# A change to a kernel

A Trainium2 kernel in raw Bass. Each change is traced through the code before it is run; then its result is given, and at the end why.

## The inputs

From the reference program:

~~~python
D_MODEL = 1024
BATCH = 1
SEQ = 128
DEPTH = 2
DEC_BATCH = 1
DEC_SEQ = 256
PAST_LEN = 128
GRID_W = 64
MIX_W = D_MODEL // 4
N_BRANCH = 4
MLSTM_HEADS = 4
MLSTM_DK = MIX_W // MLSTM_HEADS
MLSTM_DV = MIX_W // MLSTM_HEADS
NA_HEADS = 4
NA_HEAD_DIM = MIX_W // NA_HEADS
NA_WIN_R = 8
NA_WIN_C = 16
DIFF_HEADS = 4
DIFF_V_DIM = MIX_W // DIFF_HEADS
DIFF_QK_DIM = DIFF_V_DIM // 2
SSM_HEADS = 4
SSM_HEAD_DIM = MIX_W // SSM_HEADS
SSM_GROUPS = 2
SSM_STATE = 64
SSM_CONV_K = 5
SSM_CONV_CH = MIX_W + 2 * SSM_GROUPS * SSM_STATE
CHUNK = 64
Q_BLOCK = 128
N_EXPERTS = 16
EXPERT_FF = 1024
CAPACITY_FACTOR = 2
ROPE_BASE = 10000.0
EPS = 1e-6
SPLITS = (MIX_W, MIX_W, MIX_W, MIX_W, 4 * MLSTM_HEADS, MIX_W, MIX_W, MIX_W, MIX_W, MIX_W, MIX_W, MIX_W, SSM_CONV_CH, 2 * SSM_HEADS, N_BRANCH * D_MODEL)
IN_COLS = sum(SPLITS)
kernel_name = 'hybrid_diffusion_mlstm_na_diff_ssd_ec_step'
~~~

The reference program's inputs, by name, type and shape:

~~~text
x_prompt: float32 [1, 128, 1024]
x_sample: float32 [1, 256, 1024]
cache_na_k: float32 [1, 2, 128, 4, 64]
cache_na_v: float32 [1, 2, 128, 4, 64]
cache_diff_k: float32 [1, 2, 128, 4, 64]
cache_diff_v: float32 [1, 2, 128, 4, 64]
state_mlstm_C: float32 [1, 2, 2, 4, 64, 64]
state_mlstm_n: float32 [1, 2, 2, 4, 64]
state_mlstm_m: float32 [1, 2, 2, 4]
state_ssm: float32 [1, 2, 2, 4, 64, 64]
c: float32 [1, 1024]
c_ctx: float32 [1024]
norm1_w: float32 [2, 1024]
norm2_w: float32 [2, 1024]
w_ada: float32 [2, 1024, 6144]
b_ada: float32 [2, 6144]
w_in: float32 [2, 1024, 7448]
mlstm_gate_b: float32 [2, 2, 2, 4]
mlstm_norm_w: float32 [2, 256]
na_qnorm_w: float32 [2, 64]
na_knorm_w: float32 [2, 64]
na_rpb: float32 [2, 4, 15, 31]
diff_qnorm_w: float32 [2, 32]
diff_knorm_w: float32 [2, 32]
diff_lambda: float32 [2, 4, 32]
diff_norm_w: float32 [2, 64]
ssm_conv_w: float32 [2, 5, 512]
ssm_conv_b: float32 [2, 512]
ssm_dt_bias: float32 [2, 2, 4]
ssm_a_log: float32 [2, 2, 4]
ssm_d: float32 [2, 4]
ssm_norm_w: float32 [2, 256]
w_branch: float32 [2, 4, 256, 1024]
w_out: float32 [2, 1024, 1024]
w_router: float32 [2, 1024, 16]
w_gate: float32 [2, 16, 1024, 1024]
w_up: float32 [2, 16, 1024, 1024]
w_down: float32 [2, 16, 1024, 1024]
~~~

## The kernel

This version passes the check below. Parts that the changes do not touch are left out, as marked.

~~~python
import math
from contextlib import ExitStack
import numpy as np
import concourse.bass as bass
from concourse import mybir
F32 = mybir.dt.float32
F32R = mybir.dt.float32r
I32 = mybir.dt.int32
ALU = mybir.AluOpType
ACT = mybir.ActivationFunctionType
AX = mybir.AxisListType
D = 1024
KC = D // 128
L = 2
TT = 3
T = 128 * TT
NE = 16
IN_COLS = 7448
EPS = 1e-6
NEG = -1e30
RING = 4
# ... lines 22 to 43 left out
SEEN = ((((0, 0),), ((1, 128),), ((1, 256), (2, 384))), (((0, 0),), ((1, 128), (2, 256)), ((2, 384),)))
def constants():
# ... lines 46 to 68 left out
    qc = np.arange(128) % 64
    lo = np.clip(qc - 8, 0, 48)[:, None]
    kc = np.arange(64)[None, :]
    put("win", np.where((kc >= lo) & (kc < lo + 16), 0.0, NEG))
# ... lines 73 to 78 left out
    put("eps", EPS)
    put("mhalf", -0.5)
    return c
N_PROJ = 23
PROJ_TILES = ((C_MQ, 512, 4), (C_NQ, 512, 7), (C_XBC, 512, 11), (C_MV, 512, 14), (C_NV, 512, 17), (C_DK, 512, 20), (C_SZ, 256, 23))
JOB_SITES = (("xs", "g0"), ("nq", "g1"), ("na_in", "p0 g2"),
# ... lines 85 to 92 stand in the diff
JOBS = [({"g": "gate", "p": "part", "s": "sum"}[_w[0]], int(_w[1:])) for _part in JOB_ORDER for _w in _part.split()]
NJ = len(JOBS)
def _job_tiles():
    found = [("gate", 0, -1), ("gate", 1, -1), ("ada", 0, -1)]
    found += [("gate", i, JOBS.index(("gate", 4 * i - 5)) + 1) for i in range(2, 8)]
# ... lines 98 to 140 left out
Q_GATE, Q_BRANCH, Q_OUT, NQ = 26, 58, 66, 74
# ... lines 142 to 145 left out
        before = PROJ_TILES[i - 1][2] if i else 0
# ... lines 147 to 158 left out
    tiles = [t[:2] for t in JOB_TILES]
    for j in range(NJ):
        for _ in range(2):
# ... lines 162 to 188 left out
def trunk_program(nc, dr, outs):
    (y_prompt, y_sample, new_na_k, new_na_v, new_diff_k, new_diff_v, new_C, new_n, new_m, new_ssm) = outs
    with ExitStack() as ctx:
        def sb(name, shape):
            return ctx.enter_context(nc.sbuf_tensor(name, shape, F32))
        sem = {n: ctx.enter_context(nc.semaphore(n)) for n in SEMS}
        landed = [ctx.enter_context(nc.semaphore(f"landed{i}")) for i in range(SLOTS)]
        par_in = [ctx.enter_context(nc.semaphore(f"par_in{i}")) for i in range(3)]
        dve_step = ctx.enter_context(nc.semaphore("dve_step"))
        st_dma = {n: ctx.enter_context(nc.semaphore("st_" + n)) for n in ("k", "v", "C", "m", "ssm", "y")}
        spilled = [ctx.enter_context(nc.semaphore(f"spilled{i}")) for i in range(8)]
        gate_in = [ctx.enter_context(nc.semaphore(f"gate_in{i}")) for i in range(4)]
        x_store = nc.dram_tensor("x_store", (L, 128, KC * T), F32, kind="Internal").ap()
        spill = nc.dram_tensor("gates_spill", (L, 8, 128, 3, T), F32, kind="Internal").ap()
        PS = ctx.enter_context(nc.psum_tensor("banks", [128, 8, 512], F32))
# ... lines 204 to 210 left out
        def rounded(v):
            return bass.AP(as_fp32r[v.tensor.name], v.offset, v.ap)
# ... lines 213 to 229 left out
        def RP(name):
            o, w = ROW[name]
            return rowp[:, o:o + w]
# ... lines 233 to 250 left out
        V1 = t([TT, 4, 65])
        MO = t([TT, 256])
        NAQK = t([TT, 512])
# ... lines 254 to 256 left out
        DQK = t([TT, 512])
# ... lines 258 to 260 left out
        QKT = t([4, T])
        XS = t([4, T])
        base_ctx = t.at[0]
        KRAW = t([2, 256])
# ... lines 265 to 267 left out
        t.at[0] = end_ctx
# ... lines 269 to 273 left out
        BM = t([2, 4, 256])
# ... lines 275 to 277 left out
        ED = t([4, 384])
        EDf = ED.rearrange("p a b -> p (a b)")
        XTM = t([TT, 256])
        C0 = t([2, 2, 130])
        H0 = t([256])
        ROWS = t([3, T])
        TM = t([3, T])
        KW = ROWS[:, 1:3, :].rearrange("p a b -> p (a b)")[:, 0:512].rearrange("p (a b c) -> p a b c", a=2, b=4)
        BTM = ROWS[:, 1:3, :].rearrange("p a b -> p (a b)")[:, 512:640]
        base_gates = t.at[0]
        GATES = t([8, T])
        end_mix = t.at[0]
        r = region(base_nv, base_nv + 2 * 768)
        XDT = r([2, TT, 4, 64])
        r = region(base_ctx, end_ctx)
        NUM = r([2 * TT, 4, 65])
        r = region(base_cw, end_cw)
        W1 = r([1536])
        W2 = r([1536])
        WX = work[:, base_cw:base_cw + 2304]
        r = region(base_pr, end_pr)
        PM = r([8, 512])
# ... lines 300 to 304 left out
        r.at[0] = 0
        MIX = r([8, T])
        TMPB = r([4, T])
        GT = [WX[:, 0:1152], WX[:, 1152:2304], r([1152]), r([1152])]
        GT = [v.rearrange("p (a b) -> p a b", a=3) for v in GT]
        RSTD = W2[:, 0:T]
        QF = QKT.rearrange("p a b -> p (a b)")
        CN_OUT = QF[:, 0:520].rearrange("p (a b c) -> p a b c", a=2, b=4)
        SS_OUT = QF[:, 520:1032].rearrange("p (a b) -> p a b", a=8)
        WSMH = GATES[:, 0:1, :].rearrange("p a b -> p (a b)")[:, 0:192].rearrange("p (a b) -> p a b", a=KC)
        GRAW = GATES[:, 1, :]
# ... lines 316 to 322 stand in the diff
        H2M = m([TT, D])
        H2MH = m([TT, D])
        SEL = m([TT, NE, 32])
        SELG = m([TT, NE, 32])
# ... lines 327 to 373 left out
        WS = st([16])
        EMT = st([TT, 8])
        SS = st([TT * 24])
        RS = st([TT * 24])
# ... lines 378 to 393 left out
        def over(ap, axis, n):
            v = ap.unsqueeze(axis)
            shape = list(v.shape)
            shape[axis] = n
            return v.broadcast_to(shape)
# ... lines 399 to 433 left out
        def _(sp):
            def load(key, w, c0=0, width=512):
                slot = LANDING[key][0]
                rows = w.shape[0] // 128
                dst = ring[:, slot, 0:rows * width].rearrange("p (k n) -> p k n", n=width)
# ... lines 439 to 447 left out
            def load_rows(l, i):
# ... lines 449 to 458 left out
                dst = ring[:, slot, :] if slot < RING else (SLOT4 if slot == 4 else SLOT6)
# ... lines 460 to 474 left out
            for l in range(L):
# ... lines 476 to 491 left out
                for h in range(4):
                    for qr in range(4):
                        off = l * 4 * 465 + h * 465 + (7 - qr) * 31 - 48
                        src = bass.AP(dr["rpb_rev"].tensor, off, [[1, 64], [31, 4], [1, 64]])
                        dst = BM[64 * (qr % 2):64 * (qr % 2) + 64, qr // 2, h, :].rearrange("p (a b) -> p a b", a=4)
# ... lines 497 to 519 left out
                    sp.wait_ge(sem["bp_evac"], 8 * (l + 1))
# ... lines 521 to 539 left out
                    sp.wait_ge(sem["bp_evac"], 8 * (l + 1))
# ... lines 541 to 553 left out
            for g in range(6):
                h, t = g // 3, g % 3
                dst = y_prompt[0] if t == 0 else y_sample[0, 128 * (t - 1):128 * t, :]
# ... lines 557 to 560 left out
        def _(pool):
# ... lines 562 to 597 left out
                pool.wait_ge(sem["st_evac"], 3 * l + 2)
# ... lines 599 to 602 left out
                pool.wait_ge(sem["st_evac"], 3 * l + 3)
# ... lines 604 to 607 left out
                    pool.wait_ge(sem["mix_ready"], 8 * l + dc + 1)
# ... lines 609 to 619 left out
        def _(pe):
# ... lines 621 to 665 left out
            for l in range(L):
# ... lines 667 to 736 left out
                def job():
                    j = jobs[0]
                    jobs[0] += 1
                    kind, i = JOBS[j]
                    if j >= 2:
                        pe.wait_ge(sem["job_evac"], NJ * l + j - 1)
                    else:
                        pe.wait_ge(sem["proj_evac"], N_PROJ * l + (19, N_PROJ)[j])
                    if kind == "sum":
                        pe.wait_ge(sem["job_evac"], NJ * l + JOBS.index(("part", i)) + 1)
                        mm = ada_sum(job_bank(j), MPL(i))
                    elif kind == "part":
                        mm = ada_partial(job_bank(j), tile(("mix", l, 7 + [t_[:2] for t_ in JOB_TILES].index(("ada", i)))))
                    else:
                        hi, lo_ = next_quarter()[0]
                        for k in range(KC):
                            mm = three_passes(PS[:, job_bank(j), 0:T], (hi[:, k, :], lo_[:, k, :]), h_in(k), k == 0, k == KC - 1)
                    mm.then_inc(sem["job_out"], 1)
# ... lines 755 to 771 left out
                def na_scores(u):
# ... lines 773 to 779 left out
                    if t == "p":
                        lo = 64 * h
                        for c in range(2):
                            mm = pe.matmul(PS[:, b, c * 128:(c + 1) * 128], NAT[lo:lo + 64, c, 0:128], NAT[lo:lo + 64, 2 + c, 0:128], start=True, stop=True)
                    else:
                        lo, c = 64 * (h % 2), h // 2
# ... lines 786 to 832 left out
                def df_scores(u):
# ... lines 834 to 838 left out
                    for mp in range(2):
                        b = 2 + 2 * (u % 2) + mp
                        lo, c = 32 * ((2 * h + mp) % 4), (2 * h + mp) // 4
# ... lines 842 to 857 left out
                def df_out(u):
                    pe.wait_ge(sem["dpt_evac"], 12 * l + u + 1)
                    if u:
                        pe.wait_ge(sem["do_evac"], 12 * l + u)
                    t, h = dunits[u]
                    vs = [DV[:, 0, h * 64:h * 64 + 64]] if t == 0 else [DV[:, 1, h * 64:h * 64 + 64], DV[:, 2, h * 64:h * 64 + 64], VC[:, 1, h * 64:h * 64 + 64]]
                    for c, v in enumerate(vs):
                        mm = pe.matmul(PS[:, 7, 0:64], PTS[:, u % 2, c * 128:(c + 1) * 128], v, start=(c == 0), stop=(c == len(vs) - 1))
                    mm.then_inc(sem["do_out"], 1)
                for i in range(12):
                    df_scores(i)
                    for _ in range(DF_JOBS[i]):
                        job()
                    if i >= 1:
                        df_turn(i - 1)
                    if i >= 2:
                        df_out(i - 2)
                def scan_scores(kT, qT):
                    pe.matmul(PS[:, 2, 0:128], kT(0), qT(0, 1), start=True, stop=True)
                    pe.matmul(PS[:, 2, 128:384], kT(1), qT(1, 3), start=True, stop=True)
                    pe.matmul(PS[:, 3, 0:256], kT(2), qT(1, 3), start=True, stop=True).then_inc(sem["sT_out"], 1)
                def decay_row(kind, c):
                    h, d = c // 2, c % 2
                    if c >= 4:
                        pe.wait_ge(sem["e_ready"], 16 * l + 8 * kind + c - 3)
# ... lines 883 to 916 stand in the diff
                    mm.then_inc(sem["num_out"], 1)
                pe.wait_ge(sem["num_evac"], 9 * l + 4)
                for c in range(2):
# ... lines 920 to 965 stand in the diff
                pe.wait_ge(sem["num_evac"], 9 * (l + 1))
                for g in range(6):
                    t, half = g // 2, g % 2
                    srcs = (MO, NAQK) if half == 0 else (DQK, SZ)
# ... lines 970 to 972 left out
                job()
                pe.wait_ge(sem["brt_evac"], 6 * (l + 1))
                pe.wait_ge(sem["brt_lo"], 6 * (l + 1))
                for dc in range(8):
                    if dc == 1:
                        pe.wait_ge(sem["job_evac"], NJ * (l + 1))
                    if dc >= 2:
                        pe.wait_ge(sem["bp_evac"], 8 * l + dc - 1)
# ... lines 981 to 988 left out
                for dcs in ((0, 1), (2,), (3,), (4,), (5,), (6,), (7,)):
                    w = {dc: next_quarter()[0] for dc in dcs}
                    if dcs[0] in (0, 2):
                        pe.wait_ge(sem["bp_evac"], 8 * l + 7 + dcs[0] // 2)
# ... lines 993 to 1154 left out
        def _(act):
            def copy(dst, src, scale=1.0):
                return act.activation(dst, src, ACT.Copy, scale=scale)
# ... lines 1158 to 1193 left out
            for l in range(L):
                split = [0]
                def high_parts(until):
                    while split[0] < until:
                        q = split[0]
                        split[0] += 1
                        for i in tiles_begun(q):
                            slot, v = LANDING[("mix", l, i)]
                            act.wait_ge(landed[slot], v)
                        if q >= 4:
                            name, v = quarter_end(l, q - 4)
                            act.wait_ge(sem[name], v)
                        elif l:
                            act.wait_ge(sem["yd_out"], NE * l)
                        else:
                            act.wait_ge(sem["ada_part"], EARLY)
                        for w, hi in quarter(q):
                            ins = copy(rounded(hi), w)
                        ins.then_inc(sem["hi_ready"], 1)
# ... lines 1213 to 1263 left out
                act.activation(LAM[:, 0:2], LAM[:, 0:2], ACT.Exp).then_inc(sem["tm_exp"], 1)
                act.wait_ge(sem["ntr_out"], 4 * l + 1)
                copy(KCT, PS[:, 6, :].rearrange("p (a b) -> p a b", a=4)).then_inc(sem["ntr_evac"], 1)
                jobs = [0]
                def take_job(split=True):
                    j = jobs[0]
                    jobs[0] += 1
                    kind, i = JOBS[j]
                    act.wait_ge(sem["job_out"], NJ * l + j + 1)
                    if kind == "part":
                        ins = copy(MPL(i), PS[:, job_bank(j), :].rearrange("p (a b) -> p a b", a=2))
                    elif kind == "sum":
                        ins = copy(mod[:, 4 * (EARLY + i):4 * (EARLY + i) + 4, :], PS[:, job_bank(j), 0:8].rearrange("p (a b) -> p a b", a=4))
                    else:
                        if 8 <= i:
                            act.wait_ge(spilled[i % 8], 16 * (SPILLED // 8 * l + i // 8))
                        ins = act.activation(GATES[:, i % 8, :], PS[:, job_bank(j), 0:T], ACT.Tanh, scale=0.5)
                    ins.then_inc(sem["job_evac"], 1)
                    if j and JOBS[j - 1][0] == "gate" and JOBS[j - 1][1] < SPILLED:
                        g = JOBS[j - 1][1]
                        act.wait_ge(sem["job_evac"], NJ * l + j)
                        act.dma_start(spill[l, g % 8, :, g // 8, :], GATES[:, g % 8, :]).then_inc(spilled[g % 8], 16)
                    if split:
                        high_parts(AHEAD[j])
# ... lines 1288 to 1291 left out
                copy(BTM, PS[:, 5, 256:384]).then_inc(sem["xtr_evac"], 1)
                take_job()
                for i, b in enumerate((7, 4, 5)):
                    act.wait_ge(sem["ntr_out"], 4 * l + i + 2)
                    copy(NAT[:, :, i * 128:(i + 1) * 128], PS[:, b, :].rearrange("p (a b) -> p a b", a=4)).then_inc(sem["ntr_evac"], 1)
# ... lines 1297 to 1307 left out
                def na_turned(u):
                    act.wait_ge(sem["pt_out"], 10 * l + u + 1)
                    w = 256 if u < 2 else 384
                    copy(PTS[:, u % 2, 0:w], PS[:, 4 + u % 2, 0:w]).then_inc(sem["pt_evac"], 1)
# ... lines 1312 to 1321 left out
                for t in range(TT):
                    act.wait_ge(sem["dtr_out"], 3 * l + t + 1)
                    copy(NAT[:, :, t * 128:(t + 1) * 128], PS[:, 2 + t, :].rearrange("p (a b) -> p a b", a=4)).then_inc(sem["dtr_evac"], 1)
                def df_exp(u):
                    act.wait_ge(sem["d_max"], 12 * l + u + 1)
                    w = 128 if u < 4 else 384
                    for mp in range(2):
                        ins = act.activation(ED[:, 2 * (u % 2) + mp, 0:w], PS[:, 2 + 2 * (u % 2) + mp, 0:w], ACT.Exp,
                                             scale=32 ** -0.5, bias=DMX[:, u % 2, mp:mp + 1], accum_out=DSUM[:, u % 2, mp:mp + 1])
                    ins.then_inc(sem["d_exp"], 1)
                def df_turned(u):
                    act.wait_ge(sem["dpt_out"], 12 * l + u + 1)
                    w = 128 if u < 4 else 384
                    copy(PTS[:, u % 2, 0:w], PS[:, 6, 0:w]).then_inc(sem["dpt_evac"], 1)
                for i in range(13):
                    if i < 12:
                        df_exp(i)
                        for _ in range(DF_JOBS[i]):
                            take_job(False)
# ... lines 1341 to 1368 stand in the diff
                    act.wait_ge(sem["brt_out"], 6 * l + g + 1)
                    copy(rounded(BRT[:, 4 * half:4 * half + 4, t * 128:(t + 1) * 128]), PS[:, 2 + g, :].rearrange("p (a b) -> p a b", a=4)).then_inc(sem["brt_evac"], 1)
# ... lines 1371 to 1387 stand in the diff
                    act.wait_ge(sem["x1_ready"], 8 * l + k + 1)
                    squares(k)
                root(l, 1)
                if l < L - 1:
                    ada_early(l + 1, 0)
                modulate(l, 1)
                for t in range(TT):
                    act.wait_ge(sem["rt_max"], l + 1)
                    ins = act.activation(AFF[:, t, :], PS[:, 7, 16 * t:16 * t + 16], ACT.Exp, bias=RMX[:, t:t + 1], accum_out=RSUM[:, t:t + 1])
                ins.then_inc(sem["rt_exp"], 1)
                for g in range(6):
                    t, half = g // 2, g % 2
                    act.wait_ge(sem["h2t_out"], 6 * l + g + 1)
                    copy(rounded(H2MH[:, t, 512 * half:512 * half + 512]), PS[:, g, :])
                    copy(H2M[:, t, 512 * half:512 * half + 512], PS[:, g, :]).then_inc(sem["h2t_evac"], 1)
                if l < L - 1:
                    ada_early(l + 1, 2)
                for half in range(2):
                    act.wait_ge(sem["xf_out"], 2 * l + half + 1)
                    copy(XF[0:64, half, :], PS[0:64, half, :])
                    copy(XF[64:128, half, :], PS[0:64, 2 + half, :]).then_inc(sem["xf_evac"], 1)
# ... lines 1409 to 1420 left out
                def down_side(e):
# ... lines 1422 to 1425 left out
                    copy(HTT[:, e % 2, :, :], PS[:, 4, :].rearrange("p (a b) -> p a b", a=4)).then_inc(sem["ht_evac"], 1)
                def take_y(e):
# ... lines 1428 to 1435 left out
                    copy(YP[o:o + 32, eb, 512:1024], PS[96:128, b, :]).then_inc(sem["yd_evac"], 1)
                tanh_a(0)
                for q in range(16):
                    act.wait_ge(sem["xg_out"], 18 * l + 2 + q + 1)
                    copy(XG[:, q // 2, 2:NE, q % 2, :], PS[:, 4 + q % 4, 0:448].rearrange("p (a b) -> p a b", b=32)).then_inc(sem["xg_evac"], 1)
# ... lines 1441 to 1458 left out
            for g in range(6):
                h, t = g // 3, g % 3
                act.wait_ge(sem["yt_out"], g + 1)
                copy(YOUT[:, t, 512 * h:512 * h + 512], PS[:, (4, 5, 7, 0, 1, 2)[g], :]).then_inc(sem["yt_evac"], 1)
        @block.vector
        def _(dve):
            steps = [0]
            def step():
                steps[0] += 1
                return steps[0]
            TTo, TS, STT = dve.tensor_tensor, dve.tensor_scalar, dve.scalar_tensor_tensor
            def inverse_root(a, b, scratch):
                x, y, w_ = SS[:, a:b], RS[:, a:b], scratch[:, 0:b - a]
                TS(y.bitcast(I32), x.bitcast(I32), 1, None, ALU.logical_shift_right).then_inc(dve_step, 1)
                dve.wait_ge(dve_step, step())
                TS(y.bitcast(I32), y.bitcast(I32), -1, 0x5F3759DF, ALU.mult, ALU.add).then_inc(dve_step, 1)
                dve.wait_ge(dve_step, step())
                for _ in range(3):
                    STT(w_, y, -0.5, x, ALU.mult, ALU.mult).then_inc(dve_step, 1)
                    dve.wait_ge(dve_step, step())
                    TTo(w_, w_, y, ALU.mult).then_inc(dve_step, 1)
                    dve.wait_ge(dve_step, step())
                    STT(y, w_, 1.5, y, ALU.add, ALU.mult).then_inc(dve_step, 1)
                    dve.wait_ge(dve_step, step())
# ... lines 1483 to 1492 left out
            for l in range(L):
                lam_init = 0.8 - 0.6 * math.exp(-0.3 * l)
# ... lines 1495 to 1642 left out
                for t in range(2):
                    x4 = DQK[:, 1 + t, :].rearrange("p (g c) -> p g c", c=32)
                    cos = over(K("cos")[:, 32 * t:32 * t + 32], 1, 16)
                    TTo(W1[:, 512 * t:512 * t + 512].rearrange("p (g c) -> p g c", c=32), x4, cos, ALU.mult).then_inc(dve_step, 1)
# ... lines 1647 to 1658 left out
                TS(LAM[:, 3:4], LAM[:, 2:3], -lam_init, None, ALU.add).then_inc(sem["dfn_ready"], 1)
                dve.wait_ge(sem["dfn_ready"], l + 1)
                na_s = 64 ** -0.5
                def na_in(u):
# ... lines 1663 to 1666 left out
                    if u < 2:
                        TS(ED[:, 2 + i, 0:256], PS[:, 2 + i, 0:256], na_s, None, ALU.mult).then_inc(dve_step, 1)
# ... lines 1669 to 1671 left out
                    else:
                        t, h = (u - 2) // 4, (u - 2) % 4
                        TS(ED[:, 2 + i, 256:384], PS[:, 2 + i, 256:384], na_s, None, ALU.mult)
                        STT(ED[:, 2 + i, 0:256], PS[:, 2 + i, 0:256], na_s, BM[:, t, h, :], ALU.mult, ALU.add).then_inc(dve_step, 1)
                        dve.wait_ge(dve_step, step())
                        dve.tensor_reduce(SMX[:, i, 0:1], ED[:, 2 + i, :], AX.X, ALU.max, negate=True).then_inc(sem["s_read"], 1)
# ... lines 1678 to 1696 left out
                def df_max(u):
# ... lines 1698 to 1701 left out
                    dve.tensor_reduce(SMX[:, i, :], PS[:, 2 + 2 * i:4 + 2 * i, 0:w], AX.X, ALU.max, negate=True).then_inc(dve_step, 1)
                    dve.wait_ge(dve_step, step())
                    TS(DMX[:, i, :], SMX[:, i, :], 32 ** -0.5, None, ALU.mult).then_inc(sem["d_max"], 1)
                def df_mix(u):
# ... lines 1706 to 1712 left out
                    STT(ED[:, 2 * i, 0:w], ED[:, 2 * i + 1, 0:w], DREC[:, i, 1:2], ED[:, 2 * i, 0:w], ALU.mult, ALU.add).then_inc(sem["d_ready"], 1)
                def df_take(u):
                    dve.wait_ge(sem["do_out"], 12 * l + u + 1)
                    t, h = u // 4, u % 4
                    dve.tensor_copy(DQK[:, t, h * 64:h * 64 + 64], PS[:, 7, 0:64]).then_inc(sem["do_evac"], 1)
# ... lines 1718 to 1724 left out
                def head_norm(src, n, c, scale, eps, power, lo):
                    w_ = W2[:, 0:n * c].rearrange("p (a b) -> p a b", a=n)
                    TTo(w_, src, src, ALU.mult).then_inc(dve_step, 1)
                    dve.wait_ge(dve_step, step())
                    dve.tensor_reduce(SS[:, 0:n], w_, AX.X, ALU.add).then_inc(dve_step, 1)
                    dve.wait_ge(dve_step, step())
# ... lines 1731 to 1748 stand in the diff
                        k = 16 * l + 8 * kind + c
                        dve.wait_ge(sem["row_out"], k + 1)
                        if c >= 2:
                            dve.wait_ge(sem["pm_ready"], k - 1)
                        row = PS[:, 4 + c % 4, :]
                        e = EDf[:, 512 * (c % 2):512 * (c % 2) + 512]
                        bias = [tmn[:, t, d, kind, h:h + 1] for t in range(TT)]
                        M = K("mask")
                        STT(e[:, 0:128], row[:, 0:128], bias[0], M[:, 0:128] if d == 0 else M[:, 256:384], ALU.subtract, ALU.add)
                        if d == 0:
                            STT(e[:, 128:384], row[:, 128:384], bias[1], M[:, 0:256], ALU.subtract, ALU.add)
                            ins = STT(e[:, 384:512], row[:, 256:384], bias[2], M[:, 0:128], ALU.subtract, ALU.add)
                        else:
                            STT(e[:, 128:256], row[:, 128:256], bias[1], M[:, 256:384], ALU.subtract, ALU.add)
                            ins = STT(e[:, 256:512], row[:, 128:384], bias[2], M[:, 128:384], ALU.subtract, ALU.add)
                        ins.then_inc(sem["e_ready"], 1)
                    def scored(c):
                        h, d = c // 2, c % 2
                        k = 16 * l + 8 * kind + c
                        dve.wait_ge(sem["e_exp"], k + 1)
                        dve.wait_ge(sem["sT_out"], 6 * l + (h + 1 if kind == 0 else 5 + h // 2))
                        e = EDf[:, 512 * (c % 2):512 * (c % 2) + 512]
                        dve.tensor_copy(WS[:, 8 * kind + 4 * d + h:8 * kind + 4 * d + h + 1], e[:, 127:128] if d == 0 else e[:, 0:1])
                        if d == 0:
                            TTo(PM[:, c, 0:384], e[:, 0:384], PS[:, 2, 0:384], ALU.mult)
                            ins = TTo(PM[:, c, 384:512], e[:, 384:512], PS[:, 3, 128:256], ALU.mult)
                        else:
                            TTo(PM[:, c, 0:256], e[:, 0:256], PS[:, 2, 0:256], ALU.mult)
                            ins = TTo(PM[:, c, 256:512], e[:, 256:512], PS[:, 3, 0:256], ALU.mult)
                        ins.then_inc(sem["pm_ready"], 1)
                    exponent(0)
                    for c in range(1, 8):
                        exponent(c)
                        scored(c - 1)
                    scored(7)
                decays(0)
                for i, (t, d, b, bq) in enumerate(((0, 0, 2, None), (0, 1, 3, None), (1, 0, 4, 5), (1, 1, 6, 7), (2, 0, 2, 3), (2, 1, 4, 5))):
                    dve.wait_ge(sem["num_out"], 9 * l + i + 1)
                    dst = NUM[:, 2 * t + d, :, :]
                    src = PS[:, b, 0:260].rearrange("p (a b) -> p a b", a=4)
                    if bq is None:
                        ins = dve.tensor_copy(dst, src)
                    else:
                        qc = PS[:, bq, 0:260].rearrange("p (a b) -> p a b", a=4)
                        TTo(dst, qc, over(WPT[:, t, 4 * d:4 * d + 4], 2, 65), ALU.mult).then_inc(dve_step, 1)
                        dve.wait_ge(dve_step, step())
                        ins = TTo(dst, dst, src, ALU.add)
                    ins.then_inc(sem["num_evac"], 1)
                dve.wait_ge(sem["kt_out"], l + 1)
                for d in range(2):
                    ins = TTo(KW[:, d, :, :], PS[:, 6, 0:256].rearrange("p (a b) -> p a b", a=4), over(WS[:, 4 * d:4 * d + 4], 2, 64), ALU.mult)
                ins.then_inc(sem["kw_ready"], 1)
                dve.wait_ge(st_dma["v"], 32 * (l + 1))
                for d in range(2):
                    for t in range(TT):
# ... lines 1804 to 1809 stand in the diff
                STT(SS[:, 0:24], den, -1.0, den, ALU.mult, ALU.max).then_inc(dve_step, 1)
                dve.wait_ge(dve_step, step())
                TTo(SS[:, 0:24], SS[:, 0:24], emt, ALU.max).then_inc(dve_step, 1)
                dve.wait_ge(dve_step, step())
                dve.reciprocal(SS[:, 0:24], SS[:, 0:24]).then_inc(dve_step, 1)
                dve.wait_ge(dve_step, step())
                hn = W2.rearrange("p (a b) -> p a b", a=24)
                TTo(hn, NUM[:, :, :, 0:64].rearrange("p a b c -> p (a b) c"), over(SS[:, 0:24], 2, 64), ALU.mult).then_inc(dve_step, 1)
                dve.wait_ge(dve_step, step())
                hs = NUM.rearrange("p a b c -> p (a b c)")[:, 0:768].rearrange("p (a b) -> p a b", b=64)
                h2 = W2.rearrange("p (t d h c) -> p t d (h c)", t=TT, d=2, h=4)
# ... lines 1821 to 1823 left out
                head_norm(hs, 12, 64, 4.0 / 64, 4 * EPS, 4 * l + 3, 0)
                TTo(hs, hs, over(RS[:, 0:12], 2, 64), ALU.mult).then_inc(dve_step, 1)
                dve.wait_ge(dve_step, step())
                TTo(hs3, hs3, over(RP("mlstm_norm"), 1, TT), ALU.mult).then_inc(dve_step, 1)
                dve.wait_ge(dve_step, step())
# ... lines 1829 to 1844 stand in the diff
                        ins.then_inc(dve_step, 1)
                        dve.wait_ge(dve_step, step())
                        for d in range(2):
                            w_ = W2[:, 0:512].rearrange("p (g d c) -> p g d c", g=2, d=2)[:, :, d, :]
                            y3 = Y[:, t, :].rearrange("p (g c) -> p g c", g=2)
# ... lines 1850 to 1858 stand in the diff
                TTo(Y, Y, SZ[:, :, :], ALU.mult).then_inc(dve_step, 1)
                dve.wait_ge(dve_step, step())
                head_norm(Y, 3, 256, 1.0 / 256, 4 * EPS, 4 * (l + 1), 0)
                TTo(Y, Y, over(RS[:, 0:3], 2, 256), ALU.mult).then_inc(dve_step, 1)
                dve.wait_ge(dve_step, step())
                TTo(SZ[:, :, :], Y, over(RP("ssm_norm"), 1, TT), ALU.mult).then_inc(sem["br_ready"], 1)
                dve.wait_ge(sem["job_evac"], NJ * l + JOBS.index(("sum", 7)) + 1)
                TTo(mod[:, 16:48, :], mod[:, 16:48, :], over(CP("b_ada")[:, 16:48], 2, 2), ALU.add).then_inc(dve_step, 1)
                dve.wait_ge(dve_step, step())
                STT(amp[:, 1, :, :], mod[:, 32:40, :], 1.0, over(CP("norm2"), 2, 2), ALU.add, ALU.mult)
                TS(mod[:, 16:24, :], mod[:, 16:24, :], 0.5, None, ALU.mult)
                TS(mod[:, 40:48, :], mod[:, 40:48, :], 0.5, None, ALU.mult).then_inc(dve_step, 1)
                dve.wait_ge(dve_step, step())
                for g in range(6):
# ... lines 1873 to 1875 left out
                    TTo(rounded(BRTL[o]), PS[:, 2 + g, :].rearrange("p (a b) -> p a b", a=4), rounded(BRT[o]), ALU.subtract).then_inc(sem["brt_lo"], 1)
                dve.wait_ge(sem["brt_evac"], 6 * (l + 1))
                for name, k in (("k", 2), ("v", 2), ("C", 4), ("ssm", 1)):
                    dve.wait_ge(st_dma[name], 16 * k * (l + 1))
                dve.memset(TMPB[:, 0, 0:1], 0.0).then_inc(sem["tokens_free"], 1)
                dve.wait_ge(sem["tokens_free"], l + 1)
                for dc in range(8):
# ... lines 1883 to 1897 stand in the diff
                    dve.wait_ge(sem["wo_out"], 8 * l + dc + 1)
                    for g, (a, b) in enumerate(segs):
                        ins = STT(xT[:, dc, a:b], PS[:, 5 - dc % 4, a:b], mod[:, 16 + dc, g:g + 1], xT[:, dc, a:b], ALU.mult, ALU.add)
                    ins.then_inc(sem["x1_ready"], 1)
# ... lines 1902 to 1906 left out
                dve.tensor_reduce(RMX, PS[:, 7, 0:48].rearrange("p (a b) -> p a b", a=TT), AX.X, ALU.max, negate=True).then_inc(sem["rt_max"], 1)
# ... lines 1908 to 1910 left out
                TTo(AFF, AFF, over(RSUM, 2, NE), ALU.mult).then_inc(sem["aff_ready"], 1)
# ... lines 1912 to 1920 left out
                TS(MSK[0:NE, :], WK[0:NE, :], 0.0, None, ALU.is_lt).then_inc(dve_step, 1)
# ... lines 1922 to 1928 left out
                TS(POS, PS[:, 7, 0:48].rearrange("p (a b) -> p a b", a=TT), -1.0, None, ALU.add).then_inc(dve_step, 1)
                dve.wait_ge(dve_step, step())
                for t in range(TT):
                    TTo(rounded(SEL[:, t, :, :]), over(K("iota"), 1, NE), over(POS[:, t, :], 2, 32), ALU.is_equal).then_inc(sem["sel_ready"], 1)
# ... lines 1933 to 1945 left out
                for e in range(NE):
# ... lines 1947 to 1955 left out
                    STT(SA, TH, 1.0, PS[:, 2 * (e % 2), :], ALU.add, ALU.mult).then_inc(dve_step, 1)
# ... lines 1957 to 2013 left out
~~~

## The check

Each version is built for the chip and then run in the instruction-level simulator with its race detector on. The run must end, and the outputs must be finite and agree with the reference within bounds. A version can fail by a data race, a semaphore race, a deadlock, NaN or inf, wrong values, a read of memory that it has not written, or a refusal by the build. The simulator fills memory that was never written with NaN and refuses most reads of bytes that still belong to an earlier tile. The race detector takes semaphore waits and drains, with what follows from them, as order. Queue order serves between TensorE's matmuls and transposes, except in the row-tile case below; on another engine it does not order a compute instruction's write after an earlier compute instruction's read, whatever the distance. It also counts as data races, when nothing orders them, two engines on one PSUM bank and 32-partition quadrant, reads included; two matmuls from different row tiles of one tiling mode into one bank and quadrant; and two Pool instructions in which different Q7 cores both read or both write the same 16 partitions, the cores being counted from each operand's start partition. A wait on an engine's compute instruction covers its earlier compute instructions. Most reads of SBUF or PSUM bytes last written under another tensor's name are refused, padding included.

## Change 1, to the kernel above

~~~diff
--- before.py
+++ after.py
@@ -85,8 +85,8 @@
              ("na", "s0"), ("na", "g3"), ("na", "p1"), ("na", "g4"), ("na", "s1"), ("na", "g5"), ("na", "p2"), ("na", "g6"), ("na", "s2"), ("na", "g7"),
              ("df", "g8"), ("df", "g9"), ("df", "g10"), ("df", "g11"), ("df", "g12"), ("df", "g13"),
              ("df", "g14"), ("df", "g15"), ("df", "g16"), ("df", "g17"), ("df", "g18"), ("df", "g19"),
-             ("scan0", "p3 g20 s3 g21 p4 s4 g22"), ("state0", "p5 g23"), ("scan1", "g24 s5 p6 g25 s6 g26 g27"), ("state1", "g28"),
-             ("tail", "p7 g29 s7 g30"), ("branch", "g31"))
+             ("scan0", "g20"), ("scan0", "p3"), ("scan0", "g21 s3"), ("scan0", "g22"), ("scan0", "p4 g23"),
+             ("state0", "s4 p5"), ("scan1", "g24"), ("scan1", "s5 g25"), ("state1", "p6 g26 s6"), ("tail", "g27 p7 g28 s7 g29 g30"), ("branch", "g31"))
 JOB_ORDER = tuple(_s[1] for _s in JOB_SITES)
 NA_JOBS = [len(_s[1].split()) for _s in JOB_SITES if _s[0] == "na"]
 DF_JOBS = [len(_s[1].split()) for _s in JOB_SITES if _s[0] == "df"]
@@ -316,7 +316,7 @@
         HH_IN = xT
         MIXH = work[:, base_qk:base_qk + KC * T].rearrange("p (a b) -> p a b", a=KC)
         def MPL(i):
-            return KRAW if i % 2 == 0 else NAQK[:, 1:3, 256:512]
+            return KRAW if i < 3 else NAQK[:, 1:3, 256:512]
         m = region(0, WORK)
         XG = m([KC, NE, 2, 32])
         base_sel = m.at[0]
@@ -883,34 +883,52 @@
                     r = 32 * kind + 64 * d + h
                     pe.matmul(PS[:, 4 + c % 4, 0:T], ident[:, r:r + 1].broadcast_to([128, 128]), ROWS[:, 0, :], start=True, stop=True)\
                         .then_inc(sem["row_out"], 1)
+                def scores(kind, i):
+                    if kind == 0:
+                        lo, ch = 64 * (i % 2), i // 2
+                        scan_scores(lambda s_: QKT[lo:lo + 64, 2 + ch, s_ * 128:(s_ + 1) * 128],
+                                    lambda a, b: QKT[lo:lo + 64, ch, a * 128:b * 128])
+                    else:
+                        lo = 64 * i
+                        scan_scores(lambda s_: XS[lo:lo + 64, 2, s_ * 128:(s_ + 1) * 128],
+                                    lambda a, b: XS[lo:lo + 64, 3, a * 128:b * 128])
+                def over_keys(dst, h, pairs, v):
+                    for i, (d, ks, off) in enumerate(pairs):
+                        mm = pe.matmul(dst, PM[:, 2 * h + d, off:off + 128], v(d, ks), start=(i == 0), stop=(i == len(pairs) - 1))
+                    return mm
                 df_turn(11)
                 df_out(10)
                 pe.wait_ge(sem["d_exp"], 12 * (l + 1))
-                for c in range(8):
-                    decay_row(0, c)
-                    if 1 <= c <= 6:
-                        job()
-                    if c == 1:
-                        df_out(11)
-                        pe.wait_ge(sem["do_evac"], 12 * (l + 1))
-                    if c % 2 == 0:
-                        h = c // 2
-                        lo, ch = 64 * (h % 2), h // 2
-                        if c:
-                            pe.wait_ge(sem["pm_ready"], 16 * l + c)
-                        scan_scores(lambda s_: QKT[lo:lo + 64, 2 + ch, s_ * 128:(s_ + 1) * 128],
-                                    lambda a, b: QKT[lo:lo + 64, ch, a * 128:b * 128])
+                decay_row(0, 0)
+                decay_row(0, 1)
+                scores(0, 0)
+                df_out(11)
+                pe.wait_ge(sem["do_evac"], 12 * (l + 1))
+                decay_row(0, 2)
+                decay_row(0, 3)
                 job()
-                def over_keys(dst, pairs, v):
-                    for i, (d, ks, off) in enumerate(pairs):
-                        mm = pe.matmul(dst, PM[:, 2 * h + d, off:off + 128], v(d, ks), start=(i == 0), stop=(i == len(pairs) - 1))
-                    return mm
+                job()
+                pe.wait_ge(sem["pm_ready"], 16 * l + 2)
+                scores(0, 1)
+                decay_row(0, 4)
+                decay_row(0, 5)
+                job()
+                job()
+                pe.wait_ge(sem["pm_ready"], 16 * l + 4)
+                scores(0, 2)
+                decay_row(0, 6)
+                decay_row(0, 7)
+                job()
+                pe.wait_ge(sem["pm_ready"], 16 * l + 6)
+                scores(0, 3)
+                job()
+                job()
                 pe.wait_ge(sem["pm_ready"], 16 * l + 8)
                 for i, (t, d, b, bq) in enumerate(((0, 0, 2, None), (0, 1, 3, None), (1, 0, 4, 5), (1, 1, 6, 7), (2, 0, 2, 3), (2, 1, 4, 5))):
                     if i >= 4:
                         pe.wait_ge(sem["num_evac"], 9 * l + i - 2)
                     for h in range(4):
-                        mm = over_keys(PS[:, b, 65 * h:65 * h + 65], [(d, ks, off) for ks, off in SEEN[d][t]], lambda _, ks: V1[:, ks, h, :])
+                        mm = over_keys(PS[:, b, 65 * h:65 * h + 65], h, [(d, ks, off) for ks, off in SEEN[d][t]], lambda _, ks: V1[:, ks, h, :])
                     if bq is not None:
                         for ch in range(2):
                             mm = pe.matmul(PS[:, bq, 130 * ch:130 * ch + 130], QKT[:, ch, t * 128:(t + 1) * 128], C0[:, ch, d, :], start=True, stop=True)
@@ -920,46 +938,48 @@
                     mm = pe.transpose(PS[:, 6, c * 128:(c + 1) * 128], QKT[:, 2 + c, 0:128], ident)
                 mm.then_inc(sem["kt_out"], 1)
                 job()
+                job()
                 pe.wait_ge(sem["kw_ready"], 2 * l + 1)
                 pe.wait_ge(sem["num_evac"], 9 * l + 5)
                 for d in range(2):
                     for h in range(4):
                         mm = pe.matmul(PS[0:64, 7 if d == 0 else 2, 65 * h:65 * h + 65], KW[:, d, h, :], V1[:, 0, h, :], start=True, stop=True)
                 mm.then_inc(sem["st_out"], 1)
+                pe.wait_ge(sem["num_evac"], 9 * l + 6)
+                decay_row(1, 0)
+                decay_row(1, 1)
+                decay_row(1, 2)
+                pe.wait_ge(sem["st_evac"], 3 * l + 2)
+                scores(1, 0)
+                decay_row(1, 3)
                 job()
-                pe.wait_ge(sem["st_evac"], 3 * l + 2)
-                pe.wait_ge(sem["num_evac"], 9 * l + 6)
-                for c in range(8):
-                    decay_row(1, c)
-                    if 1 <= c <= 6:
-                        job()
-                    if c % 4 == 0:
-                        lo = 64 * (c // 4)
-                        if c:
-                            pe.wait_ge(sem["pm_ready"], 16 * l + 8 + c)
-                        scan_scores(lambda s_: XS[lo:lo + 64, 2, s_ * 128:(s_ + 1) * 128],
-                                    lambda a, b: XS[lo:lo + 64, 3, a * 128:b * 128])
+                decay_row(1, 4)
+                decay_row(1, 5)
+                job()
+                job()
+                decay_row(1, 6)
+                decay_row(1, 7)
+                pe.wait_ge(sem["pm_ready"], 16 * l + 12)
+                scores(1, 1)
+                job()
+                job()
                 job()
                 pe.wait_ge(sem["pm_ready"], 16 * l + 16)
-                for t, b, bq in ((0, 2, None), (1, 3, (4, 5)), (2, 6, (7, 2))):
+                for t, b, bq in ((0, 2, None), (1, 3, 4), (2, 6, 7)):
                     for h in range(4):
-                        mm = over_keys(PS[:, b, 64 * h:64 * h + 64], [(d, ks, off) for d in range(2) for ks, off in SEEN[d][t]],
+                        mm = over_keys(PS[:, b, 64 * h:64 * h + 64], h, [(d, ks, off) for d in range(2) for ks, off in SEEN[d][t]],
                                        lambda d, ks: XDT[:, d, ks, h, :])
                     if bq is not None:
                         for g in range(2):
-                            if t == 2 and g == 1:
-                                pe.wait_ge(sem["num_evac"], 9 * l + 7)
-                            mm = pe.matmul(PS[:, bq[g], 0:256], XS[64 * g:64 * g + 64, 3, t * 128:(t + 1) * 128], H0[64 * g:64 * g + 64, :], start=True, stop=True)
+                            mm = pe.matmul(PS[:, bq, 256 * g:256 * g + 256], XS[64 * g:64 * g + 64, 3, t * 128:(t + 1) * 128], H0[64 * g:64 * g + 64, :], start=True, stop=True)
                     mm.then_inc(sem["num_out"], 1)
-                job()
                 pe.wait_ge(sem["kw_ready"], 2 * l + 2)
-                pe.wait_ge(sem["num_evac"], 9 * l + 8)
                 for d in range(2):
                     for h in range(4):
                         c = 4 * d + h
-                        mm = pe.matmul(PS[0:64, 3, 64 * c:64 * c + 64], KW[:, d, h, :], BTM[:, 64 * (h // 2):64 * (h // 2) + 64], start=True, stop=True)
+                        mm = pe.matmul(PS[0:64, 5, 64 * c:64 * c + 64], KW[:, d, h, :], BTM[:, 64 * (h // 2):64 * (h // 2) + 64], start=True, stop=True)
                 mm.then_inc(sem["st_out"], 1)
-                for _ in range(4):
+                for _ in range(6):
                     job()
                 pe.wait_ge(sem["br_ready"], l + 1)
                 pe.wait_ge(sem["st_evac"], 3 * (l + 1))
@@ -1341,28 +1361,32 @@
                     if i >= 1:
                         df_turned(i - 1)
                     high_parts(AHEAD[jobs[0] - 1])
-                def combos(kind, taken):
-                    for _ in range(taken[0]):
+                def decayed(kind, c):
+                    act.wait_ge(sem["e_ready"], 16 * l + 8 * kind + c + 1)
+                    i = c % 2
+                    act.activation(EDf[:, 512 * i:512 * i + 512], EDf[:, 512 * i:512 * i + 512], ACT.Exp).then_inc(sem["e_exp"], 1)
+                for c in range(8):
+                    decayed(0, c)
+                    if c >= 2:
                         take_job()
-                    for c in range(8):
-                        act.wait_ge(sem["e_ready"], 16 * l + 8 * kind + c + 1)
-                        i = c % 2
-                        act.activation(EDf[:, 512 * i:512 * i + 512], EDf[:, 512 * i:512 * i + 512], ACT.Exp).then_inc(sem["e_exp"], 1)
-                        for _ in range(taken[c + 1]):
-                            take_job()
-                combos(0, (2, 0, 1, 1, 1, 1, 0, 1, 0))
+                take_job()
                 act.activation(W1[:, 0:768].rearrange("p (a b) -> p a b", a=TT), MO[:, :, :], ACT.Tanh, scale=0.5)
                 act.activation(W1[:, 768:1536].rearrange("p (a b) -> p a b", a=TT), SZ[:, :, :], ACT.Tanh, scale=0.5).then_inc(sem["tanh_out"], 1)
+                take_job()
                 take_job()
                 act.wait_ge(sem["st_out"], 2 * l + 1)
                 for d in range(2):
                     copy(CN_OUT[0:64, d, :, :], PS[0:64, 7 if d == 0 else 2, 0:260].rearrange("p (a b) -> p a b", a=4)).then_inc(sem["st_evac"], 1)
+                for c in range(8):
+                    decayed(1, c)
+                    if 2 <= c <= 4:
+                        take_job()
                 take_job()
-                combos(1, (2, 1, 1, 0, 1, 1, 0, 1, 0))
+                take_job()
                 take_job()
                 act.wait_ge(sem["st_out"], 2 * l + 2)
-                copy(SS_OUT[0:64, :, :], PS[0:64, 3, :].rearrange("p (a b) -> p a b", a=8)).then_inc(sem["st_evac"], 1)
-                for _ in range(4):
+                copy(SS_OUT[0:64, :, :], PS[0:64, 5, :].rearrange("p (a b) -> p a b", a=8)).then_inc(sem["st_evac"], 1)
+                for _ in range(6):
                     take_job()
                 for g in range(6):
                     t, half = g // 2, g % 2
@@ -1371,17 +1395,18 @@
                 take_job()
                 for slot in spilled:
                     act.wait_ge(slot, 16 * (SPILLED // 8) * (l + 1))
-                for dc in range(8):
+                for dc in range(4):
                     if dc == 0:
                         act.wait_ge(sem["br_ready"], l + 1)
                     if dc == 2:
                         act.wait_ge(sem["tokens_free"], l + 1)
-                    if dc >= 4:
-                        high_parts(Q_BRANCH + dc + 1)
-                        act.wait_ge(sem["mix_ready"], 8 * l + dc - 3)
                     act.dma_start(GT[dc % 4], spill[l, dc]).then_inc(gate_in[dc % 4], 16)
-                for dc in range(4, 8):
+                for dc in range(8):
                     high_parts(Q_BRANCH + dc + 5)
+                    act.wait_ge(sem["bp_evac"], 8 * l + dc + 1)
+                    copy(rounded(MIXH[:, dc, :]), MIX[:, dc, :]).then_inc(sem["mix_ready"], 1)
+                    if dc < 4:
+                        act.dma_start(GT[dc], spill[l, dc + 4]).then_inc(gate_in[dc], 16)
                 for k in range(KC):
                     if k < 4:
                         high_parts(Q_OUT + k + 5)
@@ -1731,18 +1756,6 @@
                     TS(SS[:, 0:n], SS[:, 0:n], scale, eps, ALU.mult, ALU.add).then_inc(dve_step, 1)
                     dve.wait_ge(dve_step, step())
                     inverse_root(0, n, W2[:, 1464:1536])
-                dve.wait_ge(sem["do_evac"], 12 * (l + 1))
-                dve.tensor_copy(W1[:, 0:768].rearrange("p (a b) -> p a b", a=TT), DQK[:, :, 0:256]).then_inc(dve_step, 1)
-                dve.wait_ge(dve_step, step())
-                o3 = W1[:, 0:768].rearrange("p (a b) -> p a b", b=64)
-                head_norm(o3, 12, 64, 1.0 / 64, EPS, 4 * l + 2, 0)
-                TTo(o3, o3, over(RS[:, 0:12], 2, 64), ALU.mult).then_inc(dve_step, 1)
-                dve.wait_ge(dve_step, step())
-                for t in range(TT):
-                    ins = STT(DQK[:, t, 0:256].rearrange("p (a b) -> p a b", a=4), W1[:, 256 * t:256 * t + 256].rearrange("p (a b) -> p a b", a=4), 1.0 - lam_init,
-                              over(RP("diff_norm"), 1, 4), ALU.mult, ALU.mult)
-                ins.then_inc(dve_step, 1)
-                dve.wait_ge(dve_step, step())
                 def decays(kind):
                     def exponent(c):
                         h, d = c // 2, c % 2
@@ -1804,6 +1817,11 @@
                         ins = TTo(XDT[:, d, t, :, :], XTM[:, t, :].rearrange("p (a b) -> p a b", a=4), over(DTM[:, t, 4 * d:4 * d + 4], 2, 64), ALU.mult)
                 ins.then_inc(dve_step, 1)
                 dve.wait_ge(dve_step, step())
+                decays(1)
+                dve.wait_ge(sem["pm_ready"], 16 * (l + 1))
+                for d in range(2):
+                    ins = TTo(KW[:, d, :, :], XDT[:, d, 0, :, :], over(WS[:, 8 + 4 * d:12 + 4 * d], 2, 64), ALU.mult)
+                ins.then_inc(sem["kw_ready"], 1)
                 dve.wait_ge(sem["num_evac"], 9 * l + 6)
                 den = NUM[:, :, :, 64:65].rearrange("p a b c -> p (a b c)")
                 emt = EMT.rearrange("p a b -> p (a b)")
@@ -1829,16 +1847,31 @@
                 dve.wait_ge(sem["tanh_out"], 1 + (l + 1))
                 STT(MO[:, :, :], W1[:, 0:768].rearrange("p (a b) -> p a b", a=TT), 1.0, hs3, ALU.add, ALU.mult).then_inc(dve_step, 1)
                 dve.wait_ge(dve_step, step())
-                decays(1)
+                dve.wait_ge(sem["do_evac"], 12 * (l + 1))
+                o4 = DQK[:, :, 0:256].rearrange("p t (h c) -> p t h c", h=4)
+                w4 = W2[:, 0:768].rearrange("p (t h c) -> p t h c", t=TT, h=4)
+                TTo(w4, o4, o4, ALU.mult).then_inc(dve_step, 1)
+                dve.wait_ge(dve_step, step())
+                dve.tensor_reduce(SS[:, 0:12], W2[:, 0:768].rearrange("p (a b) -> p a b", a=12), AX.X, ALU.add).then_inc(dve_step, 1)
+                dve.wait_ge(dve_step, step())
+                TS(SS[:, 0:12], SS[:, 0:12], 1.0 / 64, EPS, ALU.mult, ALU.add).then_inc(dve_step, 1)
+                dve.wait_ge(dve_step, step())
+                inverse_root(0, 12, W2[:, 1464:1536])
+                TTo(o4, o4, over(RS[:, 0:12].rearrange("p (t h) -> p t h", t=TT), 3, 64), ALU.mult).then_inc(dve_step, 1)
+                dve.wait_ge(dve_step, step())
+                for t in range(TT):
+                    ins = STT(o4[:, t, :, :], o4[:, t, :, :], 1.0 - lam_init, over(RP("diff_norm"), 1, 4), ALU.mult, ALU.mult)
+                ins.then_inc(dve_step, 1)
+                dve.wait_ge(dve_step, step())
                 Y = NUM.rearrange("p a b c -> p (a b c)")[:, 0:768].rearrange("p (t c) -> p t c", t=TT)
-                for t, b, bq in ((0, 2, None), (1, 3, (4, 5)), (2, 6, (7, 2))):
+                for t, b, bq in ((0, 2, None), (1, 3, 4), (2, 6, 7)):
                     dve.wait_ge(sem["num_out"], 9 * l + 7 + t)
                     y4 = Y[:, t, :].rearrange("p (a b) -> p a b", a=4)
                     TTo(y4, XTM[:, t, :].rearrange("p (a b) -> p a b", a=4), over(RP("ssm_d"), 2, 64), ALU.mult).then_inc(dve_step, 1)
                     dve.wait_ge(dve_step, step())
                     if bq is not None:
                         for g in range(2):
-                            qc = PS[:, bq[g], 0:256].rearrange("p (a b c) -> p a b c", a=2, b=2)
+                            qc = PS[:, bq, 256 * g:256 * g + 256].rearrange("p (a b c) -> p a b c", a=2, b=2)
                             for d in range(2):
                                 w_ = W2[:, 256 * g + 128 * d:256 * g + 128 * d + 128].rearrange("p (b c) -> p b c", b=2)
                                 ins = TTo(w_, qc[:, d, :, :], over(WPT[:, t, 8 + 4 * d + 2 * g:8 + 4 * d + 2 * g + 2], 2, 64), ALU.mult)
@@ -1850,9 +1883,6 @@
                             TTo(y3, y3, w_, ALU.add).then_inc(dve_step, 1)
                             dve.wait_ge(dve_step, step())
                     TTo(Y[:, t, :], Y[:, t, :], PS[:, b, 0:256], ALU.add).then_inc(sem["num_evac"], 1)
-                for d in range(2):
-                    ins = TTo(KW[:, d, :, :], XDT[:, d, 0, :, :], over(WS[:, 8 + 4 * d:12 + 4 * d], 2, 64), ALU.mult)
-                ins.then_inc(sem["kw_ready"], 1)
                 dve.wait_ge(sem["num_evac"], 9 * (l + 1))
                 STT(SZ[:, :, :], W1[:, 768:1536].rearrange("p (a b) -> p a b", a=TT), 1.0, SZ[:, :, :], ALU.add, ALU.mult).then_inc(dve_step, 1)
                 dve.wait_ge(dve_step, step())
@@ -1883,15 +1913,15 @@
                     dve.wait_ge(sem["bp_out"], 8 * l + dc + 1)
                     dve.wait_ge(gate_in[dc % 4], 16 * (2 * l + dc // 4 + 1))
                     b = 4 - 4 * (dc % 2)
-                    STT(TMPB[:, 0:3, :], GT[dc % 4], 1.0, PS[:, b:b + 3, 0:T], ALU.add, ALU.mult)
-                    STT(TMPB[:, 3, :], GATES[:, dc, :], 1.0, PS[:, b + 3, 0:T], ALU.add, ALU.mult).then_inc(sem["bp_evac"], 1)
+                    STT(PS[:, b:b + 2, 0:T], GT[dc % 4][:, 0:2, :], 1.0, PS[:, b:b + 2, 0:T], ALU.add, ALU.mult)
+                    STT(TMPB[:, 0, :], GT[dc % 4][:, 2, :], 1.0, PS[:, b + 2, 0:T], ALU.add, ALU.mult)
+                    STT(TMPB[:, 1, :], GATES[:, dc, :], 1.0, PS[:, b + 3, 0:T], ALU.add, ALU.mult).then_inc(dve_step, 1)
+                    dve.wait_ge(dve_step, step())
+                    TTo(PS[:, b, 0:T], PS[:, b, 0:T], TMPB[:, 0, :], ALU.add)
+                    TTo(TMPB[:, 1, :], PS[:, b + 1, 0:T], TMPB[:, 1, :], ALU.add).then_inc(dve_step, 1)
+                    dve.wait_ge(dve_step, step())
+                    TTo(MIX[:, dc, :], PS[:, b, 0:T], TMPB[:, 1, :], ALU.add).then_inc(sem["bp_evac"], 1)
                     dve.wait_ge(sem["bp_evac"], 8 * l + dc + 1)
-                    TTo(TMPB[:, 0:2, :], TMPB[:, 0:2, :], TMPB[:, 2:4, :], ALU.add).then_inc(dve_step, 1)
-                    dve.wait_ge(dve_step, step())
-                    TTo(MIX[:, dc, :], TMPB[:, 0, :], TMPB[:, 1, :], ALU.add).then_inc(dve_step, 1)
-                    dve.wait_ge(dve_step, step())
-                    dve.tensor_copy(rounded(MIXH[:, dc, :]), MIX[:, dc, :]).then_inc(sem["mix_ready"], 1)
-                    dve.wait_ge(sem["mix_ready"], 8 * l + dc + 1)
                 for dc in range(8):
                     if dc == 0:
                         dve.wait_ge(sem["x_moved"], 32 * (l + 1))
~~~

### Trace

1. Hunks in order.
 - `JOB_SITES`: 22 jobs from scan0 to branch are regrouped.
 - `MPL(i)`: KRAW for i < 3, else NAQK[:, 1:3, 256:512].
 - PE: `scores` and `over_keys` are hoisted; scan0 and scan1 are unrolled by hand; the H0 products go to one bank each (4, 7) instead of (4, 5) and (7, 2); state1 moves from bank 3 to bank 5.
 - ACT: `combos` becomes `decayed`; SS_OUT is read from bank 5; the MIXH copy, `mix_ready` and the later GT loads move here.
 - DVE: the diff norm moves after the mLSTM norm and works in place in DQK with W2; `decays(1)` and the second KW move earlier; the reads follow the bank change; the branch sum uses PSUM in place.

2. Job counts. The new scan0 sites hold 7 jobs (g20, p3, g21, s3, g22, p4, g23), state0 2, scan1 3, state1 3, tail 6, branch 1: 22. The old sites gave 7+2+7+1+4+1 = 22. PE calls `job()` 2+2+1+2 = 7, then 2, then 1+2+3 = 6, then 6, then 1. ACT takes 6+1, then 2, then 3+3, then 6, then 1. The three sequences agree.

3. Can a new part overwrite MPL before its sum has read it? p5 directly follows s4, and both use NAQK. ACT copies p5 only after `act.wait_ge(sem["job_out"], NJ * l + j + 1)`, whose increment PE makes after the s4 matmul. p0, s0, p1, s1, p2 share KRAW under the same rule, and all precede the writes of NUM over that region. This is ordered.

4. Does scan0 deadlock? PE issues rows 0 and 1, scores 0, df_out(11), rows 2 and 3, two jobs, then waits for pm_ready 2. DVE's exponent(2) needs row 2, already issued, and scored(1) needs e_exp 2 and sT_out 1. ACT takes job 1 after decayed(0,2) and job 2 after decayed(0,3); both rows are out. Middle trip: scores 1, then rows 4 and 5 (e_ready 1, 2), and pm_ready 4 needs exponent(4), whose row is out. Last: rows 6 and 7, one job, pm_ready 6, scores 3, two jobs, pm_ready 8. Every wait has an earlier supplier. Which hi quarters `AHEAD` asks for is computed in left-out lines.

5. Are the scan0 banks and ED free? Bank 7 gets row 3 only after `do_evac` 12(l+1); bank 6 gets row 2 after df_out(11), which waits for dpt_evac. DVE's df_take(11) waits for do_out 12(l+1), so PE has read ED before exponent(0) writes EDf. The removed DVE wait on do_evac loses nothing here.

6. Scan1 banks. Row 0 (bank 4) follows num_evac 9l+6; row 2 (bank 6) follows kw_ready 2l+1, so the kt data has been read. scores(1, 0) writes banks 2 and 3 after st_evac 3l+2, with num_evac 6 already past; row 3 (bank 7) follows that same st_evac. Row 4 waits for e_ready 16l+9. ACT takes g24, s5, g25 at c = 2, 3, 4, and rows 3 and 4 are issued before the jobs that depend on them. pm_ready 16l+12 needs scored(3), which needs sT_out 5. No cycle appears.

7. The early second KW: could PE still read the first? DVE waits for row_out of kind 1, which PE increments after the state0 matmuls; WS is covered by `dve.wait_ge(sem["pm_ready"], 16 * (l + 1))`. The write is ordered.

8. The changed H0 products. Old: `PS[:, bq[g], 0:256]`, one bank per g, (4, 5) for t = 1. New: `pe.matmul(PS[:, bq, 256 * g:256 * g + 256], XS[64 * g:64 * g + 64, 3, ...], H0[64 * g:64 * g + 64, :], start=True, stop=True)`. At t = 1, g = 0 the operands start at partition 0 with K = 64: row tile at row 0, output bank 4, columns 0-255, partitions 0-127. At g = 1 they start at partition 64: row tile at row 64, output bank 4, columns 256-511, the same four quadrants.
 Does anything order the two? The loop holds no wait, and the only increment, `num_out`, comes after both. The Trainium skill's PSUM page says that different row tiles may not access one bank at the same time, that software must synchronise them, and that column disjointness does not help: a collision was measured for two TensorE writes from different row tiles into one bank and quadrant. The check states that queue order does not serve across row tiles. This is a data race. It repeats at t = 2 in bank 7, and in both layers.

9. Is the same shape already harmless elsewhere? The C0 products read QKT[:, ch, ...], all 128 partitions, so there is one row tile. In `scan_scores` one `lo` serves all three matmuls, and the next head sits behind a pm_ready wait. The new pair alone puts two row tiles in one bank unordered.

10. State1 in bank 5: its rows 1 and 5 were read before pm_ready 16l+16, and no H0 product uses bank 5 now. SS_OUT reads it after st_out 2l+2. That is clean.

11. Diff norm in place: o4 is [128, 3, 4, 64], w4 matches it, and RS expanded at axis 3 gives the same shape. A dve_step wait separates each dependent pair, and W2 was last read before such a wait. The `power` argument of `head_norm` is unused in the printed body. Whether the next layer's row parameters can arrive before this later read of diff_norm lies in left-out lines.

12. Branch sum. Each DVE instruction takes one PSUM tensor input, in fp32, which is legal. The TMPB and bank reads wait on dve_step; MIX is published by bp_evac. ACT waits for bp_evac 8l+dc+1 before the MIXH copy and before refilling GT[dc], and gate_in then reaches 16(2l+2) for dc >= 4. At dc = 0, `high_parts(63)` needs the end of quarter 58, the branch product of dc 0, which depends on no later ACT work. At dc = 7 the limit 70 needs quarter 65. No hang.

13. Weighing: the waits and counts hold, and the values look right arithmetically. The one fault that every schedule meets is the pair of H0 matmuls from row tiles 0 and 64 in bank 4, then in bank 7. The forecast is a data race report on PSUM in layer 0, at t = 1 of the second scan's output.

Verdict before the run: it fails with a data race (chance of passing: 4 in 100).

### Result

The version failed with a data race.

~~~text
PsumBankConflict: PSUM bank conflict (core 0): PE WRITE(banks) and the earlier PE WRITE(banks) both use PSUM bank 4, partitions 0-31, and nothing orders them: the earlier instruction is PE instruction #1718 and engine PE is only synchronized with PE instructions through #1669. PSUM collision: two Tensor Engine matmuls from different row tiles (stationary operands at SBUF partitions 0 and 64, tiling mode 64x128) write the same PSUM bank quadrant (partitions 0-127 and 0-127) without ordering. The PE array runs different row tiles of one tiling mode concurrently; on trn2 this is NRT error 1004 (PSUM_COLLISION) at 4 or more fp32 columns per matmul and silently wrong sums at 1-2 columns.
Prior Instruction I-3523 :  PE Matmult out=[dt.float32@banks_set+2048:[[4096, 128], [1, 256]]] in=[dt.float32@work_set+21868:[[27500, 64], [1, 256]], dt.float32@work_set+9740:[[27500, 64], [1, 128]]] start_tensor_calc=True stop_tensor_calc=True tile_size=(64, 128) tile_position=(0, 0) 
Current Instruction I-3524 :  PE Matmult out=[dt.float32@banks_set+2304:[[4096, 128], [1, 256]]] in=[dt.float32@work_set+1781868:[[27500, 64], [1, 256]], dt.float32@work_set+1769740:[[27500, 64], [1, 128]]] start_tensor_calc=True stop_tensor_calc=True tile_size=(64, 128) tile_position=(64, 0)  update:S[num_out]++1
~~~

## Trying a fix

Step 8 found this: PE #1718 (I-3523, work partition 0, cols 0-255) and I-3524 (partition 64, cols 256-511) are its t = 1 pair in bank 4. The t = 2 pair in bank 7 repeats it. A repair must give each row tile its own bank.

~~~diff
--- before.py
+++ after.py
@@ -966,11 +966,12 @@
                 job()
                 pe.wait_ge(sem["pm_ready"], 16 * l + 16)
-                for t, b, bq in ((0, 2, None), (1, 3, 4), (2, 6, 7)):
+                for t, b in ((0, 2), (1, 3), (2, 6)):
                     for h in range(4):
                         mm = over_keys(PS[:, b, 64 * h:64 * h + 64], h, [(d, ks, off) for d in range(2) for ks, off in SEEN[d][t]],
                                        lambda d, ks: XDT[:, d, ks, h, :])
-                    if bq is not None:
-                        for g in range(2):
-                            mm = pe.matmul(PS[:, bq, 256 * g:256 * g + 256], XS[64 * g:64 * g + 64, 3, t * 128:(t + 1) * 128], H0[64 * g:64 * g + 64, :], start=True, stop=True)
+                    if t == 1:
+                        for tq in range(1, TT):
+                            for g in range(2):
+                                mm = pe.matmul(PS[:, 4 + 3 * g, 256 * (tq - 1):256 * tq], XS[64 * g:64 * g + 64, 3, tq * 128:(tq + 1) * 128], H0[64 * g:64 * g + 64, :], start=True, stop=True)
                     mm.then_inc(sem["num_out"], 1)
                 pe.wait_ge(sem["kw_ready"], 2 * l + 2)
@@ -1865,12 +1866,12 @@
                 dve.wait_ge(dve_step, step())
                 Y = NUM.rearrange("p a b c -> p (a b c)")[:, 0:768].rearrange("p (t c) -> p t c", t=TT)
-                for t, b, bq in ((0, 2, None), (1, 3, 4), (2, 6, 7)):
+                for t, b in ((0, 2), (1, 3), (2, 6)):
                     dve.wait_ge(sem["num_out"], 9 * l + 7 + t)
                     y4 = Y[:, t, :].rearrange("p (a b) -> p a b", a=4)
                     TTo(y4, XTM[:, t, :].rearrange("p (a b) -> p a b", a=4), over(RP("ssm_d"), 2, 64), ALU.mult).then_inc(dve_step, 1)
                     dve.wait_ge(dve_step, step())
-                    if bq is not None:
+                    if t:
                         for g in range(2):
-                            qc = PS[:, bq, 256 * g:256 * g + 256].rearrange("p (a b c) -> p a b c", a=2, b=2)
+                            qc = PS[:, 4 + 3 * g, 256 * (t - 1):256 * t].rearrange("p (a b c) -> p a b c", a=2, b=2)
                             for d in range(2):
                                 w_ = W2[:, 256 * g + 128 * d:256 * g + 128 * d + 128].rearrange("p (b c) -> p b c", b=2)
~~~

Bank 4 now takes only row tile 0 and bank 7 only row tile 64, with t selecting the columns. All four H0 products precede the second num_out, so PE no longer writes either bank while DVE reads it. Bank 5 stays free for state1, and the counts are unchanged. The residual risk is a later fault hidden by this stop, in left-out AHEAD, load or branch lines; a pass is more likely than not. Chance of passing: 72 in 100.

The patched version passed the check.

The patched version passes the simulated check and was not run on a chip. The patch cures the fault: an H0 product in bank 4 or 7 now meets there only H0 products of its own row tile, with no wait added. Separate banks are not the only repair, as the try has it: a PE wait, before the second product, on a semaphore raised by the first would also order the pair. The t = 1 `num_out` now also covers the t = 2 H0 products, as it must, since they share banks 4 and 7 with the t = 1 products that DVE then reads. The "no longer" of the try is wrong: in change 1 bank 4 held only the t = 1 H0 products and bank 7 only those of t = 2, so PE did not write either bank during DVE's read of them. State1 in bank 5, the early KW and the job order stay.

## Why change 1 failed

The deciding rule is in the check and the message, and the Trainium skill's PSUM page agrees: different row tiles of one tiling mode may not write one bank and quadrant unordered, disjoint columns included. The old kernel used `PS[:, bq[g], 0:256]`, banks 4 and 5, then 7 and 2, so H0 products of different row tiles never met in a bank. By the skill page a chip is harmed too: error 1004 was measured at four or more columns, and here there are 256.

The trace in hindsight. Step 8 decided it, with the right pair, bank and tile rows; step 9 rightly set the neighbouring matmuls apart. The result confirms the fault at t = 1 in bank 4; the repeat at t = 2 in bank 7 was not reached. Step 1 is wrong in one detail: ACT issued the later GT loads before the change too, so they only move within ACT's order, while the MIXH copy and `mix_ready` do come over from DVE. The patched version's pass settles, for the simulator, the points left open on `AHEAD` in step 4 and on row-parameter timing in step 11, since the patch leaves those lines alone. Step 4 (`AHEAD`), step 5 (where `df_take` is called), step 11 (row loads) and step 12 (`quarter_end`) rested in part on left-out lines.

To carry over. When a change puts matmul outputs into a shared PSUM bank, compare the start partitions of the operands of every two matmuls that share a bank and quadrant: with different row tiles of one tiling mode, disjoint columns and PE queue order do not protect them, while separate banks or a semaphore wait between them do.
